# A change to a kernel

A Trainium2 kernel in raw Bass. Each change is traced through the code before it is run; then its result is given, and at the end why.

## The inputs

From the reference program:

~~~python
D_MODEL = 1024
BATCH = 1
SEQ = 512
DEPTH = 1
MOBA_HEADS = 8
MOBA_HEAD_DIM = 64
MOBA_BLOCK = 256
MOBA_TOPK = 3
MOBA_Q_CHUNK = 32
GLA_HEADS = 4
GLA_DK = D_MODEL // 2 // GLA_HEADS
GLA_DV = D_MODEL // GLA_HEADS
GLA_GATE_RANK = 16
GLA_GATE_TAU = 16.0
GLA_CHUNK = 64
T5_BUCKETS = 32
T5_MAX_DIST = 128
D_FF = 4 * D_MODEL
EPS = 1e-6
MOBA_WIDTH = MOBA_HEADS * MOBA_HEAD_DIM
GLA_K_WIDTH = GLA_HEADS * GLA_DK
GLA_V_WIDTH = GLA_HEADS * GLA_DV
IN_SPLIT_SIZES = (MOBA_WIDTH, MOBA_WIDTH, MOBA_WIDTH,
                  GLA_K_WIDTH, GLA_K_WIDTH, GLA_V_WIDTH, GLA_GATE_RANK, GLA_V_WIDTH,
                  D_MODEL, D_MODEL)
IN_SPLIT_POINTS = tuple(sum(IN_SPLIT_SIZES[:i + 1]) for i in range(len(IN_SPLIT_SIZES) - 1))
D_IN = sum(IN_SPLIT_SIZES)
DEPTH_2 = 2
FOX_HEADS = 8
FOX_HEAD_DIM = 64
FOX_WIDTH = FOX_HEADS * FOX_HEAD_DIM
RET_HEADS = 4
RET_HEAD_DIM = 128
RET_WIDTH = RET_HEADS * RET_HEAD_DIM
MIX_WIDTH = FOX_WIDTH + RET_WIDTH
D_FF_2 = 4 * D_MODEL
def setup_inputs(seed=0):
    out = dict(first_inputs(seed))
    for name, value in second_inputs(seed + 1).items():
        if name != "x":
            out[name + "_2"] = value
    return out
def setup_inputs(seed=0):
    import zlib
    import numpy as np
    out = dict(_drawn_inputs(seed))
    spreads = {}
    factors = {'moba_q_norm_g': 8.0,
     'moba_k_norm_g': 8.0,
     'gla_gate_bias': 3.581,
     'gla_out_norm_g': 3.25,
     'ret_gn_g_2': 8.0}
    for name, (base, spread) in spreads.items():
        noise = np.random.default_rng([zlib.crc32(name.encode()), seed]).standard_normal(out[name].shape)
        drawn = base * np.exp(spread * noise) if base else spread * noise
        out[name] = jnp.asarray(drawn.astype(out[name].dtype))
    for name, factor in factors.items():
        out[name] = (out[name] * factor).astype(out[name].dtype)
    return out
~~~

## The kernel

This version passes the check below. Parts that the changes do not touch are left out, as marked.

~~~python
from contextlib import ExitStack
import numpy as np
import concourse.bass as bass
from concourse import mybir
F32 = mybir.dt.float32
F32R = mybir.dt.float32r
BF16 = mybir.dt.bfloat16
U32 = mybir.dt.uint32
ALU = mybir.AluOpType
ACT = mybir.ActivationFunctionType
AX = mybir.AxisListType
KB = 1024
S = 512
NEG = -1.0e30
C_ID, C_BLK, C_GM, C_CM, C_COS, C_SIN, C_DEC, C_OH, C_END = 0, 128, 256, 384, 512, 1024, 1536, 3584, 4224
V_G1, V_G2, V_MQ, V_MK, V_GB, V_GO, V_LN1G, V_LN1B, V_LN2G, V_LN2B, V_RG, V_BF, V_T5, V_END = (
    0, 8, 16, 17, 18, 22, 24, 40, 56, 72, 88, 96, 98, 106)
def constants():
    c = np.zeros((128, C_END), np.float32)
# ... lines 20 to 26 stand in the diff
    c[:, C_COS:C_COS + S] = np.cos(ang)
    c[:, C_SIN:C_SIN + S] = np.sin(ang) * np.where(p < 64, 1.0, -1.0)[:, None]
    d = (np.arange(S)[None, :] - p[:, None]).astype(np.float64)
    for h in range(4):
        lg = np.log(1.0 - 2.0 ** (-5.0 - h))
        c[:, C_DEC + S * h:C_DEC + S * h + S] = np.where(d >= 0, np.exp(lg * np.maximum(d, 0)), 0.0)
    dist = 511 - np.arange(639)
    large = 16 + (np.log(np.maximum(dist, 1) / 16.0) / np.log(8.0) * 16).astype(np.int64)
    bucket = np.where(dist < 16, np.maximum(dist, 0), np.minimum(large, 31))
    row = np.where(dist < 0, 32, bucket)
    c[row, C_OH + np.arange(639)] = 1.0
    return c
def flat(ws):
    out = []
    for w in ws:
        if w is None:
            continue
        if isinstance(w, list):
            out += flat(w)
        else:
            out.append(w)
    return out
class Sem:
    def __init__(self, handle):
        self.h, self.n = handle, 0
class Queue:
    def __init__(self, sem):
        self.sem, self.ops, self.seen = sem, [], {}
    def op(self, fn, *waits, sem=None, inc=1, signal=True):
        need = {}
        for s, v in flat(waits):
            if v > self.seen.get(s, 0):
                need[s] = max(need.get(s, 0), v)
        self.seen.update(need)
        s = (sem or self.sem) if signal else None
        if s:
            s.n += inc
        self.ops.append((list(need.items()), fn, s, inc))
        return (s, s.n) if s else None
# ... lines 66 to 72 left out
def build(nc, xT, w_in, gate_up, w_bm, w_bg, w_out, w_up, w_down, w_in2, w_out2, w_ff1, w_ff2,
          consts, params, out, vrev, cneg):
    ctx = ExitStack()
    with ctx:
        base = -(-nc.sbuf_base // 64) * 64
        def at(name, off_kb, shape, dt=F32):
            return nc.alloc_sbuf_tensor_at(name, shape, dt, offset=base + int(off_kb * KB))
        def sem(name):
            return Sem(ctx.enter_context(nc.semaphore(name)))
        PE, V, A, G, SP = (Queue(sem(n)) for n in ("s_pe", "s_dve", "s_act", "s_pool", "s_sp"))
# ... lines 83 to 93 left out
        g0 = 112
# ... lines 95 to 97 left out
        onev = at("onev", g0 + 2, [128, 128])
        prm = at("prm", g0 + 2.5, [128, V_END])
# ... lines 100 to 104 left out
        tB = at("tB", g0 + 7, [128, S])
        accq = at("accq", g0 + 9, [128, S])
        g0 -= 1
        H = at("H", g0 + 12, [128, 8, S])
        ident, blk = cst[:, 0:128], cst[:, 128:256]
# ... lines 110 to 112 left out
        banks = [ctx.enter_context(nc.psum_tensor(f"ps{i}", [128, 512], F32)) for i in range(8)]
        free = [None] * 8
# ... lines 115 to 117 left out
        def slab(src, k0, k1, c0, c1, kind):
            v = src.rearrange("(k p) c -> p k c", p=128)[:, k0:k1, c0:c1]
            nk, ncol = k1 - k0, c1 - c0
            cuts = {"T": [(0, nk, j, min(j + 128, ncol)) for j in range(0, ncol, 128)],
# ... lines 122 to 127 left out
        def pair_cols(src, j):
            v = src.rearrange("(k p) c -> p k c", p=128)
# ... lines 130 to 133 left out
        def cols(src, c0, c1, k0=0, k1=8):
            for c in range(c0, c1, 256):
                slab(src, k0, k1, c, min(c + 256, c1), "T")
        def values(src, c0, c1):
            for c in range(c0, c1, 512):
                for k in (0, 4):
                    slab(src, k, k + 4, c, c + 512, "V")
# ... lines 141 to 180 left out
        def load_slab():
# ... lines 182 to 185 left out
            for part, (v, nk, ncol, o) in enumerate(slabs[n]):
                if n == 0 and part:
                    t_x.append(load_x(0))
# ... lines 189 to 206 left out
        def prepare():
# ... lines 208 to 212 left out
            n, part, (k0, k1, c0, c1), last = pieces[i]
            _, nk, ncol, o = slabs[n][part]
            src = stage[n % 2][:, o:o + nk * ncol].rearrange("p (k c) -> p k c", k=nk)[:, k0:k1, c0:c1]
# ... lines 216 to 222 left out
            t_hi = A.op(lambda e: e.activation(hi, src, ACT.Copy), st_landed[n, part], w_free[u], sem=s_whi)
            t_lo = V.op(lambda e: e.tensor_tensor(lo, src, hi.bitcast(F32), ALU.subtract),
# ... lines 225 to 228 left out
            if last:
# ... lines 230 to 242 left out
        def product(o, w, k, c, x, kx, first, last, *waits, tok=slice(0, S), t_x=None):
            hi, lo, t_hi, t_lo = w
            PE.op(lambda e: e.matmul(o, hi[:, k, c], x.hi[:, kx, tok], start=first, stop=False),
                  t_hi, t_x or x.t[kx], list(waits), signal=False)
            PE.op(lambda e: e.matmul(o, hi[:, k, c], x.lo[:, kx, tok], start=False, stop=False), signal=False)
            return PE.op(lambda e: e.matmul(o, lo[:, k, c], x.hi[:, kx, tok], start=False, stop=last),
                         t_lo, sem=s_wpe, signal=last)
# ... lines 250 to 253 left out
        def gemm(x, nk, evac, more=0):
            i, w = piece(more=more)
            width = w[0].shape[2]
            for c0 in range(0, width, 128):
# ... lines 258 to 260 left out
                for k in range(nk):
                    t = product(o, w, k, slice(c0, c0 + m), x, k, k == 0, k == nk - 1, free[b] if k == 0 else None)
# ... lines 263 to 266 left out
        def gemm_thin(x, dst, wait):
            i, (w, _, t_hi, t_lo) = piece()
            n, b = w.shape[2], next_bank()
            m = n - 32
            for k in range(8):
                for v in (x.hi, x.lo):
                    last = k == 7 and v is x.lo
                    t = PE.op(lambda e, k=k, v=v, last=last: e.matmul(
                        banks[b][0:n, :], w[:, k, :], v[:, k, :], start=(k == 0 and v is x.hi), stop=last),
                        t_hi, t_lo, x.t[k], free[b] if k == 0 else None, sem=s_wpe, signal=last)
# ... lines 277 to 280 left out
            free[b] = V.op(lambda e: e.tensor_tensor(dst, dst, banks[b][0:m, :], ALU.add), t)
            return free[b]
        def gemm_pair(x, evac0, evac1, order=range(8), between=None):
            two = [(piece(), next_bank()) for _ in range(2)]
            for n, k in enumerate(order):
                for (i, w), b in two:
                    t = product(banks[b][:, :], w, k, slice(0, 128), x, k, n == 0, n == 7, free[b] if n == 0 else None)
# ... lines 288 to 296 left out
        def gemm_tok(x, evac):
            first = state["bank"]
            for q in range(4):
                i, (hi, lo, t_hi, t_lo) = piece()
                for n in range(4):
                    b = (first + n) % 4
                    for k in range(2):
                        kk = 2 * q + k
                        sl = slice(128 * n, 128 * n + 128)
# ... lines 306 to 319 left out
        background, pace = [], [0.0, 0.0]
# ... lines 321 to 330 left out
        def tick():
# ... lines 332 to 336 left out
            pace[1] += pace[0]
            while pace[1] >= 1.0:
                pace[1] -= 1.0
                step_background()
        def later(*what):
            for f in what:
                for _ in range(3):
                    yield
                f()
        def spaced(what, n):
            for f in what:
                for _ in range(n):
                    yield
# ... lines 350 to 353 left out
        def split(x, k, src, t_src, sc=None, after=None):
            hi, lo = x.hi[:, k, :], x.lo[:, k, :]
            if sc is None:
                t1 = A.op(lambda e: e.activation(hi, src, ACT.Copy), t_src, x.free, after)
                t2 = V.op(lambda e: e.tensor_tensor(lo, src, hi.bitcast(F32), ALU.subtract), t1, t_src, x.free, after)
            else:
                t1 = A.op(lambda e: e.activation(hi, src, ACT.Copy, scale=sc), t_src, x.free, after)
                t2 = V.op(lambda e: e.scalar_tensor_tensor(out=lo, in0=src, scalar=sc, in1=hi.bitcast(F32),
                                                           op0=ALU.mult, op1=ALU.subtract), t1, t_src, x.free, after)
            x.t[k] = [t1, t2]
            return [t1, t2]
# ... lines 365 to 369 left out
        t_prm = A.op(lambda e: e.dma_start(prm[:, :], params), sem=s_c[4], inc=16)
        t_x = []
        load_slab()
        t_x += [load_x(k) for k in (1, 2, 3)]
# ... lines 374 to 376 left out
        c3 = V.op(lambda e: e.memset(onev[:, :], 1.0 / 256))
# ... lines 378 to 384 left out
        gup = at("gup", g0 + 92, [16, 512])
        t_gup = A.op(lambda e: e.dma_start(gup[:, :], gate_up), sem=s_c[7], inc=16)
# ... lines 387 to 389 left out
        sq = [at("sq0", g0 + 80, [128, S]), at("sq1", g0 + 82, [128, S])]
        sq_free, rb_free = [None, None], [None]
        lhs = at("t5col", g0 + 72, [33, 128])
        t5 = bass.AP(tensor=prm[:, :].tensor, offset=V_T5, ap=[[V_END, 33], [1, 8], [0, 16]])
        t_l = V.op(lambda e: e.tensor_copy(lhs[:, :].rearrange("p (h c) -> p h c", h=8), t5), t_prm)
        t_acc = None
        for k in range(8):
            split(P, k, H[:, k, :], [t_x[k // 2], t_prm], prm[:, V_G1 + k:V_G1 + k + 1])
            if k == 0:
                prepare()
            t_s = A.op(lambda e, k=k: e.activation(sq[k % 2][:, :], H[:, k, :], ACT.Square), t_x[k // 2], sq_free[k % 2])
            if k == 0:
                t_acc = V.op(lambda e: e.tensor_copy(accq[:, :], sq[0][:, :]), t_s, done(PE))
            else:
                t_acc = V.op(lambda e, k=k: e.tensor_tensor(accq[:, :], accq[:, :], sq[k % 2][:, :], ALU.add),
                             t_s, t_acc)
            sq_free[k % 2] = t_acc
        t_xread = [t_s, t_acc, P.t[7]]
        t_maskf = V.op(lambda e: e.tensor_copy(maskf[:, :], cm2[:, 128:256]), t_cm2)
        c8 = V.op(lambda e: e.tensor_copy(gmask[:, :], cm2[:, 0:128]), t_cm2)
        c9 = V.op(lambda e: e.tensor_scalar(mqs, prm[:, V_MQ:V_MQ + 1], 0.125, None, ALU.mult), t_prm)
        t_const = [c9, t_prm, t_cst]
        def rms_scale(t_acc, rb_use=None):
            t_m = PE.op(lambda e: e.matmul(banks[4][:, :], onec[:, :], accq[:, :], start=True, stop=True),
                        t_acc, free[4], t_const)
            t = A.op(lambda e: e.activation(tB[:, :], banks[4][:, :], ACT.Ln, bias=epsc), t_m, rb_free[0], t_const)
            free[4] = t
            t = A.op(lambda e: e.activation(rB[:, :], tB[:, :], ACT.Exp, scale=-0.5), t, rb_use)
# ... lines 418 to 420 left out
        def first_scale():
# ... lines 422 to 425 left out
            t = A.op(lambda e: e.activation(rcol[:, 4:8], banks[5][:, 0:4], ACT.Ln, bias=epsc), t_m)
            free[5] = t
            t_rtok.append(A.op(lambda e: e.activation(rtok, rcol[:, 4:8], ACT.Exp, scale=-0.5), t))
# ... lines 429 to 438 left out
        gqk = at("gqk", 80, [128, 8, S])
        gv = at("gv", 96, [128, 4, 1024])
        nm, sm, ri = stat[:, 0:32], stat[:, 32:64], stat[:, 64:96]
        def t5_bias():
            rev = at("rev", g0 + 69, [128, 640])
            t = []
            for b, c in ((6, 0), (7, 320)):
                t_m = PE.op(lambda e, b=b, c=c: e.matmul(banks[b][:, 0:320], lhs[:, :], oh[:, c:c + 320], start=True,
                                                         stop=True), t_l, t_oh, free[b])
                t.append(V.op(lambda e, b=b, c=c: e.tensor_copy(rev[:, c:c + 320], banks[b][:, 0:320]), t_m))
                free[b] = t[-1]
            many = bass.AP(tensor=rev[:, :].tensor, offset=0, ap=[[640, 128], [0, 8], [1, 640]])
# ... lines 451 to 453 left out
        def load_E(h, *waits):
            src = bass.AP(tensor=vrev.tensor, offset=vrev.offset + 127 + h * 128 * 640, ap=[[639, 128], [1, S]])
            t_E[h] = G.op(lambda e: e.dma_start(Eb[h % 2][:, :], src), list(waits), sem=s_E[h % 2], inc=16)
        def to_sb(dst, t_r):
            def f(o, t, dst=dst):
                return V.op(lambda e: e.tensor_tensor(dst, o, rB[0:o.shape[0], :], ALU.mult), t, t_r)
            return f
        def hp(h):
            return slice(64 * (h % 2), 64 * (h % 2) + 64)
        s_dup = [[sem(f"s_dup{p}{i}") for i in range(2)] for p in range(2)]
        class Heads:
            def __init__(self, ring):
                self.ring, self.t, self.last_score = ring, {}, {}
            def ready(self, h):
# ... lines 468 to 476 left out
            def queries(self, j, src, t, sc, *waits):
                wait = [self.room(j), list(waits)]
                ts = []
                for h in (2 * j, 2 * j + 1):
                    qs, r, other = self.tiles(h)[0], hp(h), hp(h + 1)
                    hi, x = qs[r, :], src[r, :]
                    t1 = A.op(lambda e, hi=hi, x=x: e.activation(hi, x, ACT.Copy, scale=sc), t, wait)
                    t2 = V.op(lambda e, hi=hi, x=x, qs=qs, other=other: e.scalar_tensor_tensor(
                        out=qs[other, :], in0=x, scalar=sc, in1=hi.bitcast(F32), op0=ALU.mult, op1=ALU.subtract), t1, t)
                    self.t.setdefault(h, []).append([t1, t2])
                    ts += [t1, t2]
                return ts
            def keys(self, j, src, t, *waits):
                wait = [self.room(j), list(waits)]
                ts = []
                for h in (2 * j, 2 * j + 1):
                    _, kh, kl = self.tiles(h)
                    r, other, s = hp(h), hp(h + 1), s_dup[j % 2][h % 2]
                    hi, lo, x = kh[r, :], kl[r, :], src[r, :]
                    t1 = A.op(lambda e, hi=hi, x=x: e.activation(hi, x, ACT.Copy), t, wait)
                    t2 = V.op(lambda e, hi=hi, lo=lo, x=x: e.tensor_tensor(lo, x, hi.bitcast(F32), ALU.subtract), t1, t)
                    G.op(lambda e, hi=hi, kh=kh, other=other: e.dma_start(kh[other, :], hi), t1, wait, sem=s, inc=16)
                    t3 = G.op(lambda e, lo=lo, kl=kl, other=other: e.dma_start(kl[other, :], lo), t2, wait, sem=s, inc=16)
                    self.t.setdefault(h, []).append([t1, t2, t3])
                    ts += [t1, t2]
# ... lines 502 to 507 left out
        def qk_square(heads, m, t_in):
            v, s = val[m % 2], sq[m % 2]
            t = A.op(lambda e: e.activation(s[:, :], v[:, :], ACT.Square), t_in, sq_free[m % 2])
            after_ticks(7, lambda: qk_mean(heads, m, t))
        def qk_mean(heads, m, t):
            s = sq[m % 2]
# ... lines 514 to 516 left out
            t = PE.op(lambda e: e.matmul(banks[b][:, :], blk, s[:, :], start=True, stop=True), t, free[b], t_const)
            sq_free[m % 2] = free[b] = t
            owed.append(lambda: qk_scale(heads, m, t, b))
            after_ticks(2, settle)
        def qk_scale(heads, m, t, b):
            j, v, s = m // 2, val[m % 2], sq[m % 2]
            t = A.op(lambda e: e.activation(tB[:, :], banks[b][:, :], ACT.Ln, bias=epsc), t, rb_free[0])
            free[b] = t
            t = A.op(lambda e: e.activation(s[:, :], tB[:, :], ACT.Exp, scale=-0.5), t)
            rb_free[0] = t
            gain = prm[:, V_MK:V_MK + 1] if m % 2 else mqs
            t = V.op(lambda e: e.scalar_tensor_tensor(out=v[:, :], in0=v[:, :], scalar=gain, in1=s[:, :],
                                                      op0=ALU.mult, op1=ALU.mult), t)
            sq_free[m % 2] = t
# ... lines 531 to 534 left out
        def softmax_heads(heads, vv, t_v, bias_of, finished):
# ... lines 536 to 540 left out
            def scores(n):
# ... lines 542 to 545 left out
                bias, t_b = biases[n]
# ... lines 547 to 553 left out
                t = V.op(lambda e: e.tensor_tensor_reduce(p[:, 0:w], banks[sb][:, 0:w], bias, -1.0, 3.0e38,
                                                          ALU.add, ALU.min, nm[:, c:c + 1]), t, t_b, pS_free[n % len(pS)])
                free[sb] = bias_read[n % 2] = bias_done[n] = t
                t_max[n] = t
            def exponentials(n):
# ... lines 559 to 561 left out
                t_exp[n] = A.op(lambda e: e.activation(p[:, 0:w], p[:, 0:w], ACT.Exp, bias=nm[:, c:c + 1], scale=-1.0,
# ... lines 563 to 566 left out
            def normalise(n):
                if 0 <= n < 32:
                    w, p = 128 * (n % 4 + 1), pS[n % len(pS)]
                    t_norm[n] = A.op(lambda e: e.activation(p[:, 0:w], p[:, 0:w], ACT.Copy, scale=ri[:, n:n + 1]), t_ri[n])
            def turn(n):
# ... lines 572 to 574 left out
                for j in range(i + 1):
                    t2 = PE.op(lambda e, j=j: e.transpose(banks[6][:, 128 * j:128 * j + 128],
                                                          p[:, 128 * j:128 * j + 128], ident), t, free[6])
                pS_free[n % len(pS)] = t2
                hi, lo = (x[:, i:4 * i + 1:3, :] for x in (hi_T, lo_T))
                src = banks[6][:, 0:w].rearrange("p (j q) -> p j q", j=i + 1)
                t = A.op(lambda e: e.activation(hi, src, ACT.Copy), t2, PT_free[0])
                t2 = V.op(lambda e: e.tensor_tensor(lo, src, hi.bitcast(F32), ALU.subtract), t, t2)
                free[6] = [t, t2]
                t_pt.setdefault(h, []).append([t, t2])
            def weigh(h):
                o = banks[7][:, :]
                for j in range(4):
                    for x in (hi_T, lo_T):
                        last = j == 3 and x is lo_T
                        t = PE.op(lambda e, j=j, x=x, last=last: e.matmul(
                            o[:, 128 * j:S], vv[:, j, h, :], x[:, 4 * j:3 * j + 4, :].rearrange("p b c -> p (b c)"),
                            start=(j == 0 and x is hi_T), stop=last), t_pt[h], t_v, free[7], signal=last)
                PT_free[0] = free[7] = t
                def end():
                    free[7] = finished(h, o, t)
                owed.append(end)
            bias_for(0)
            bias_for(1)
            for n in range(-3, 32):
                while not heads.ready((n + 3) // 4):
                    yield
# ... lines 602 to 605 left out
                yield
# ... lines 607 to 613 left out
                yield
            settle()
            yield
            weigh(7)
            yield
            settle()
        def split_values(vv, b, o, t, sc, *waits):
            o8 = o.rearrange("p (h d) -> p h d", h=8)
            hi, lo = vv[:, b, :, 0:64], vv[:, b, :, 64:128]
            t1 = A.op(lambda e: e.activation(hi, o8, ACT.Copy, scale=sc), t, list(waits))
            t2 = V.op(lambda e: e.scalar_tensor_tensor(out=lo, in0=o8, scalar=sc, in1=hi.bitcast(F32),
                                                       op0=ALU.mult, op1=ALU.subtract), t1, t)
            return [t1, t2]
        def both_halves(dst, o, t, *waits):
            t1 = A.op(lambda e: e.activation(dst, o[64:128, :], ACT.Copy), t, list(waits))
            return V.op(lambda e: e.tensor_tensor(dst, o[0:64, :], dst, ALU.add), t1, t)
# ... lines 630 to 634 left out
        def ev_val(m):
            def ev(o, t):
                t1 = V.op(lambda e: e.tensor_tensor(val[m % 2][:, :], o, rB[:, :], ALU.mult),
# ... lines 638 to 655 left out
            return ym_t[h // 2]
        def moba_bias(h, i):
            if i == 1 and 1 <= h < 7:
                load_E(h + 1, bias_done[4 * h - 1])
            return Eb[h % 2][:, 128 * (3 - i):S], t_E[h]
        background.append(softmax_heads(moba, vv, t_mv, moba_bias, moba_done))
        glow = at("glow", g0 + 94, [16, 512])
        t_glow = []
        pace[0] = 0.42
        t_gqk = [None] * 8
        def ev_gqk(j):
            def ev(o, t):
                t_gqk[j] = to_sb(gqk[:, j, :], t_rB)(o, t)
                return t_gqk[j]
            return ev
        for ev in (ev_val(2), ev_val(3), ev_gqk(0), ev_gqk(1), ev_val(4), ev_val(5), ev_gqk(2), ev_gqk(3),
                   ev_gqk(4), ev_val(6), ev_val(7), ev_gqk(5), ev_gqk(6), ev_gqk(7)):
            gemm(P, 8, ev)
        t_gv = []
        for half in range(2):
            def ev_gv(b, o, t, half=half):
                t_gv.append(V.op(lambda e: e.tensor_scalar(gv[:, b, 512 * half:512 * half + 512], o, rtok[:, b:b + 1],
                                                           None, ALU.mult), t, t_rtok))
                return t_gv[-1]
            gemm_tok(P, ev_gv)
        finish_background()
        t = gemm_thin(P, glow[:, :], None)
        t_glow.append(V.op(lambda e: e.tensor_tensor(glow[:, :], glow[:, :], rB[0:16, :], ALU.mult), t, t_rB))
        t_moba = [ym_t, PT_free, pS_free, free[4:8]]
        go = at("go", g0 + 28, [128, 8, S])
        gm = at("gm", g0 + 44, [128, 8, S])
        on = at("on", g0 + 60, [128, 8, S])
        Sst = at("Sst", g0 + 12, [128, 8, 256])
        b16 = at("b16", g0 + 20, [128, S])
        tm1 = at("tm1", g0 + 22, [128, S])
        tm2 = at("tm2", g0 + 24, [128, S])
        rst = at("rst", g0 + 26, [128, S])
        kiv = at("kiv", g0 + 76, [128, S])
        kdT = at("kdT", g0 + 78, [128, 4, 128])
        AT = at("AT", g0 + 10, [128, 4, 128])
        tg0 = V.op(lambda e: e.memset(rst[:, :], 1.0), t_moba)
        tg0 = V.op(lambda e: e.memset(rst[:, 0:S:64], 0.0), tg0)
        tg1 = V.op(lambda e: e.memset(AT[:, :, :], 0.0), t_moba, t_rB, t_rtok)
        t_on = [None] * 4
        def log_sigmoid(z, bias, n, t, w_a, w_b, dst_a, dst_b):
            t1 = A.op(lambda e: e.activation(dst_a, z, ACT.Abs, bias=bias), t, w_a)
            t1 = A.op(lambda e: e.activation(dst_a, dst_a, ACT.Exp, scale=-1.0), t1)
            t1 = A.op(lambda e: e.activation(dst_a, dst_a, ACT.Ln, bias=1.0), t1)
# ... lines 704 to 810 stand in the diff
                t_go[j] = V.op(lambda e: e.tensor_tensor(go[:, j, :], o, rB[:, :], ALU.mult), t, t_rB, t_moba)
                return t_go[j]
            gemm(P, 8, ev)
        for j in range(8):
            def ev(o, t, j=j):
                t_gm[j] = V.op(lambda e: e.tensor_tensor(gm[:, j, :], o, rB[:, :], ALU.mult), t, t_rB, t_moba)
                return t_gm[j]
            gemm(P, 8, ev)
        finish_background()
        t_gg = [None] * 8
        gh = at("gh", g0 + 12, [128, 8, S])
        def gate_output(j):
            s = sq[j % 2]
            t = A.op(lambda e: e.activation(s[:, :], go[:, j, :], ACT.Sigmoid), t_go[j], sq_free[j % 2])
            t = V.op(lambda e: e.tensor_tensor(s[:, :], go[:, j, :], s[:, :], ALU.mult), t)
            t = V.op(lambda e: e.tensor_tensor(go[:, j, :], on[:, j, :], s[:, :], ALU.mult), t, t_on)
            sq_free[j % 2] = t
            t_go[j] = t
        def sigmoid_of(x, j, ts):
            ts[j] = A.op(lambda e: e.activation(x[:, j, :], x[:, j, :], ACT.Sigmoid), ts[j])
        t_gla = done(PE, V, A)
        for j in range(4):
            split(Q, j, ym[:, j, :], [ym_t[j], t_on, t_gla])
        background.append(spaced([lambda j=j: gate_output(j) for j in range(8)], 3))
        background.append(spaced([lambda j=j: sigmoid_of(gm, j, t_gm) for j in range(8)], 3))
        pace[0] = 1.0
        for j in range(8):
            def ev(o, t, j=j):
                t_gg[j] = V.op(lambda e: e.tensor_tensor(gh[:, j, :], o, rB[:, :], ALU.mult), t, t_gla)
                return t_gg[j]
            gemm(P, 8, ev)
        finish_background()
        background.append(spaced([lambda j=j: sigmoid_of(gh, j, t_gg) for j in range(8)], 1))
        background.append(spaced([lambda j=j: split(P, j, go[:, j, :], t_go[j]) for j in range(8)], 2))
        xr = at("xr", g0 + 60, [128, 8, S])
        t_x = SP.op(lambda e: e.dma_start(xr[:, :, :], xv),
                    done(PE, V, A), sem=s_c[10], inc=16)
        jj = [0]
        def ev_bm(o, t):
            j = jj[0]
            jj[0] += 1
            t_gm[j] = V.op(lambda e: e.tensor_tensor(gm[:, j, :], o, gm[:, j, :], ALU.mult), t, t_gm[j])
            return t_gm[j]
        for _ in range(4):
            gemm(Q, 4, ev_bm)
        finish_background()
        for j in range(8):
            def ev(o, t, j=j):
                t1 = V.op(lambda e: e.tensor_tensor(gh[:, j, :], o, gh[:, j, :], ALU.mult), t, t_gg[j])
                t2 = V.op(lambda e: e.tensor_tensor(gh[:, j, :], gh[:, j, :], gm[:, j, :], ALU.add), t1, t_gm[j])
                t_gg[j] = t2
# ... lines 862 to 866 left out
        for j in range(8):
            def ev(o, t, j=j):
                t_h[j] = V.op(lambda e: e.tensor_tensor(H[:, j, :], o, xr[:, j, :], ALU.add), t, t_x, Q.t[j])
                return t_h[j]
            gemm(Q, 8, ev)
            split(P, j, H[:, j, :], t_h[j], prm[:, V_G2 + j:V_G2 + j + 1])
            s = sq[j % 2]
            t_s = A.op(lambda e, j=j, s=s: e.activation(s[:, :], H[:, j, :], ACT.Square), t_h[j], sq_free[j % 2])
            if j == 0:
                t_acc = V.op(lambda e: e.tensor_copy(accq[:, :], sq[0][:, :]), t_s, done(PE))
            else:
                t_acc = V.op(lambda e, s=s: e.tensor_tensor(accq[:, :], accq[:, :], s[:, :], ALU.add), t_s, t_acc)
            sq_free[j % 2] = t_acc
        rl = [at("rl0", g0 + 28, [128, S]), at("rl1", g0 + 30, [128, S])]
        fq2 = [at("f0", g0 + 32, [128, S]), at("f1", g0 + 34, [128, S])]
        def hidden(scale_tok=None):
            t_start = done(PE, V, A)
            rl_free, f_free = [t_start, t_start], [t_start, t_start]
            def up(j, o, t):
# ... lines 886 to 888 left out
                else:
                    t_r = V.op(lambda e: e.scalar_tensor_tensor(out=r[:, :], in0=o, scalar=0.0, in1=rB[:, :],
                                                                op0=ALU.max, op1=ALU.mult),
# ... lines 892 to 897 left out
        def ff(up, first, begun, whole):
            for g in range(4):
                for j in range(begun if g == 0 else 0, 8):
                    gemm(P, 8, lambda o, t, j=j: up(j, o, t))
                for j in range(whole if g == 3 else 8):
                    def ev(o, t, j=j, g=g):
                        if first and g == 0:
                            t_h[j] = V.op(lambda e: e.scalar_tensor_tensor(
                                out=H[:, j, :], in0=H[:, j, :], scalar=first, in1=o, op0=ALU.mult, op1=ALU.add),
                                t, t_h[j])
                        else:
                            t_h[j] = V.op(lambda e: e.tensor_tensor(H[:, j, :], H[:, j, :], o, ALU.add), t, t_h[j])
# ... lines 910 to 913 left out
                    if g == 3:
                        yield j
# ... lines 916 to 920 left out
        for j in (6, 7):
            def ev(o, t, j=j):
                t_h[j] = V.op(lambda e: e.tensor_tensor(H[:, j, :], H[:, j, :], o, ALU.add), t, t_h[j])
# ... lines 924 to 926 left out
        alpha = float(4 ** 0.25)
# ... lines 928 to 932 left out
        halves = (slice(0, 256), slice(256, 512))
        class Norm:
# ... lines 935 to 938 left out
            def tile(self, j):
                if j == 0:
                    self.acc = V.op(lambda e: e.tensor_copy(accq[:, :], H[:, 0, :]), t_h[0], self.start)
                else:
                    self.acc = V.op(lambda e: e.tensor_tensor(accq[:, :], accq[:, :], H[:, j, :], ALU.add),
                                    t_h[j], self.acc)
                if j == 1:
                    background.append(spaced([self.centre], 3))
                    pace[0] = 1.0
                for k in {2: (0,), 3: (1, 2), 4: (3, 4)}.get(j, ()):
                    self.deviate(k, slice(0, S))
            def centre(self):
                t = PE.op(lambda e: e.matmul(banks[4][:, :], onec[:, :], accq[:, :], start=True, stop=True),
                          self.acc, free[4])
                self.t_c = free[4] = A.op(lambda e: e.activation(cB[:, :], banks[4][:, :], ACT.Copy, scale=4.0),
                                          t, self.start)
                self.acc = [self.acc, t]
            def deviate(self, k, sl):
                t = V.op(lambda e: e.tensor_tensor(d8[:, k, sl], H[:, k, sl], cB[:, sl], ALU.subtract),
# ... lines 958 to 962 left out
                s = sq[k % 2]
                t = A.op(lambda e: e.activation(s[:, sl], d8[:, k, sl], ACT.Square), t, sq_free[k % 2])
                self.d[k] = [self.d[k], t]
                self.pending.append((k, sl, s, t))
                if len(self.pending) > 1:
                    self.add()
            def add(self):
                while self.pending:
                    k, sl, s, t = self.pending.pop(0)
                    self.acc2 = V.op(lambda e, sl=sl, s=s: e.tensor_tensor(acc2[:, sl], acc2[:, sl], s[:, sl], ALU.add),
                                     t, self.acc2)
                    sq_free[k % 2] = self.acc2
            def late(self, j, sl):
                self.acc = V.op(lambda e: e.tensor_tensor(accq[:, sl], accq[:, sl], H[:, j, sl], ALU.add),
                                t_h[j], self.acc)
                self.deviate(j, sl)
        class Half:
# ... lines 980 to 982 left out
            def mean(self):
# ... lines 984 to 986 left out
                self.t_m = free[4] = A.op(lambda e: e.activation(muB[:, sl], banks[4][:, sl], ACT.Copy), t, n.start)
                t = V.op(lambda e: e.tensor_tensor(qB[:, sl], muB[:, sl], cB[:, sl], ALU.subtract), self.t_m, n.start)
                self.q = A.op(lambda e: e.activation(qB[:, sl], qB[:, sl], ACT.Square), t)
            def minus(self, *ks):
                sl = self.sl
                for k in ks:
                    self.y[k] = V.op(lambda e, k=k: e.tensor_tensor(d8[:, k, sl], H[:, k, sl], muB[:, sl], ALU.subtract),
                                     self.t_m, t_h[k], self.n.d[k])
            def scale(self):
# ... lines 996 to 998 left out
                t = V.op(lambda e: e.tensor_tensor(qB[:, sl], banks[5][:, sl], qB[:, sl], ALU.subtract), t, self.q)
                free[5] = t
                t = A.op(lambda e: e.activation(tB[:, sl], qB[:, sl], ACT.Ln, bias=eps5), t, rb_free[0])
                self.r = A.op(lambda e: e.activation(rB[:, sl], tB[:, sl], ACT.Exp, scale=-0.5), t, n.start)
            def times(self, *ks):
                sl = self.sl
                for k in ks:
                    t = V.op(lambda e, k=k: e.tensor_tensor(d8[:, k, sl], d8[:, k, sl], rB[:, sl], ALU.mult),
                             self.r, self.y[k])
                    g, b = (prm[:, v + k:v + k + 1] for v in (self.vg, self.vb))
                    self.fin[k] = A.op(lambda e, k=k, g=g, b=b: e.activation(H[:, k, sl], d8[:, k, sl], ACT.Identity,
                                                                             bias=b, scale=g), t)
                    if self.keep:
                        self.sub[k] = A.op(lambda e, k=k: e.activation(P.hi[:, k, sl], H[:, k, sl], ACT.Copy),
                                           self.fin[k], P.free)
            def lows(self, *ks):
                sl = self.sl
                for k in ks if self.keep else ():
                    t = V.op(lambda e, k=k: e.tensor_tensor(P.lo[:, k, sl], H[:, k, sl], P.hi[:, k, sl].bitcast(F32),
                                                            ALU.subtract), self.sub[k])
                    self.sub[k] = [self.sub[k], t]
        def last_three(norm, scale, vg, vb, nxt, out_half=None, last_wide=False):
            tail = [piece(1) for _ in range(3)]
            low = [next_bank() for _ in range(3)]
            high = [next_bank(), 6, 7]
            A_, B_ = (Half(norm, sl, vg, vb, nxt is not None) for sl in halves)
            def part(p, hf, ks, then=True):
                sl, (i, w), b = halves[hf], tail[p], (low, high)[hf][p]
                for k in ks:
                    t = product(banks[b][:, sl], w, k, slice(0, 128), Q, k, k == 0, k == 7, free[b], tok=sl)
# ... lines 1029 to 1031 left out
                if scale:
                    t1 = V.op(lambda e: e.scalar_tensor_tensor(out=H[:, j, sl], in0=H[:, j, sl], scalar=scale,
                                                               in1=banks[b][:, sl], op0=ALU.mult, op1=ALU.add),
                              t, t_h[j])
                else:
                    t1 = V.op(lambda e: e.tensor_tensor(H[:, j, sl], H[:, j, sl], banks[b][:, sl], ALU.add),
# ... lines 1038 to 1051 left out
            norm.add()
# ... lines 1053 to 1056 left out
            A_.scale()
# ... lines 1058 to 1066 left out
            norm.add()
            if nxt:
                two = [(piece(1), next_bank()) for _ in range(3)]
            def head(half, ks):
                for k in ks if nxt else ():
                    for (i, w), b in two:
                        t = product(banks[b][:, half.sl], w, k, slice(0, 128), P, k, k == 0, k == 7, free[b],
                                    tok=half.sl, t_x=half.sub[k])
                        if k == 7 and half is B_:
# ... lines 1076 to 1084 left out
            B_.scale()
# ... lines 1086 to 1109 left out
            sq_free[:] = [norm.acc2, norm.acc2]
            if nxt:
                t = head(B_, range(8))
                for (_, b), ev in zip(two, nxt):
# ... lines 1114 to 1116 left out
        pS = [at(f"x_pS{i}", g0 + 12 + 2 * i, [128, S]) for i in range(2)] + [rB, tB]
# ... lines 1118 to 1135 left out
        parked = bass.AP(tensor=vrev.tensor, offset=vrev.offset, ap=[[S, 128], [128 * S, 8], [1, S]])
        def decay(h):
            return dec[:, h - 1, :] if h else accq[:, :]
        for L in range(2):
            t_ph = done(V, A, PE)
            s_l = [sem(f"s_L{L}_{i}") for i in range(5)]
            s_cb = [sem(f"s_cb{L}_{i}") for i in range(2)]
# ... lines 1143 to 1159 left out
            def ev_fl(o, t, L=L):
                t3, t2 = log_sigmoid(o, prm[0:8, V_BF + L:V_BF + L + 1], 8, t, t_ph, t_ph, lsg, lsb)
# ... lines 1162 to 1183 left out
            def load_cb(h, L=L):
                src = cneg[L][h:h + 1, :]
# ... lines 1186 to 1220 left out
            def ev_r(j):
                def ev(o, t):
                    sc = 1.0 if j < 4 else float(128 ** -0.5)
                    t1 = V.op(lambda e: e.scalar_tensor_tensor(out=rdst(j), in0=o, scalar=sc, in1=tab[:, 0, :],
                                                               op0=ALU.mult, op1=ALU.mult), t, t_tab, t_ph, Q.free)
                    t2 = V.op(lambda e: e.scalar_tensor_tensor(out=rb[0:64, :], in0=o[64:128, :], scalar=sc,
                                                               in1=tab[64:128, 1, :], op0=ALU.mult, op1=ALU.mult),
                              r_free[0])
                    t3 = V.op(lambda e: e.scalar_tensor_tensor(out=rb[64:128, :], in0=o[0:64, :], scalar=sc,
# ... lines 1230 to 1263 left out
            def retention():
                it_free, norm = t_fox, iter(())
                for h in range(4):
# ... lines 1267 to 1288 left out
                    t_o = A.op(lambda e, h=h: e.activation(yr[:, h, :], banks[6][:, :], ACT.Copy), t, t_fox)
# ... lines 1290 to 1313 left out
            t_s = [A.op(lambda e, j=j: e.activation(sg[:, j, :], rg[:, j, :], ACT.Sigmoid), t_rg[j], t_fox)
                   for j in range(4)]
            t_s = [V.op(lambda e, j=j: e.tensor_tensor(sg[:, j, :], sg[:, j, :], yr[:, j, :], ALU.mult), t_s[j], t_y[j])
# ... lines 1317 to 1356 left out
        def _(e):
# ... lines 1358 to 1360 left out
        def _(e):
            G.run(e)
        @block.scalar
        def _(e):
            A.run(e)
        @block.vector
        def _(e):
            V.run(e)
        @block.tensor
        def _(e):
            PE.run(e)
def kernel(**inputs):
# ... lines 1373 to 1379 left out
    prm = _np.zeros((128, V_END), _np.float32)
    prm[:, V_G1:V_G1 + 8] = column(a["norm1_g"][0])
    prm[:, V_G2:V_G2 + 8] = column(a["norm2_g"][0])
    for at, name in ((V_MQ, "moba_q_norm_g"), (V_MK, "moba_k_norm_g")):
# ... lines 1384 to 1387 left out
    for at, name in ((V_LN1G, "ln1_g_2"), (V_LN1B, "ln1_b_2"), (V_LN2G, "ln2_g_2"), (V_LN2B, "ln2_b_2")):
# ... lines 1389 to 1404 left out
    vrev = nc.dram_tensor("vrev", (8, 128, 640), _mybir.dt.float32, kind="Internal").ap()
    cneg = nc.dram_tensor("cneg", (2, 8, 512), _mybir.dt.float32, kind="Internal").ap()
# ... lines 1407 to 1411 left out
~~~

## The check

Each version is built for the chip and then run in the instruction-level simulator with its race detector on. The run must end, and the outputs must be finite and agree with the reference within bounds. A version can fail by a data race, a semaphore race, a deadlock, NaN or inf, wrong values, a read of memory that it has not written, or a refusal by the build. The simulator fills memory that was never written with NaN and refuses most reads of bytes that still belong to an earlier tile. The race detector takes semaphore waits and drains, with what follows from them, as order. Queue order serves between TensorE's matmuls and transposes, except in the row-tile case below; on another engine it does not order a compute instruction's write after an earlier compute instruction's read, whatever the distance. It also counts as data races, when nothing orders them, two engines on one PSUM bank and 32-partition quadrant, reads included; two matmuls from different row tiles of one tiling mode into one bank and quadrant; and two Pool instructions in which different Q7 cores both read or both write the same 16 partitions, the cores being counted from each operand's start partition. A wait on an engine's compute instruction covers its earlier compute instructions. Most reads of SBUF or PSUM bytes last written under another tensor's name are refused, padding included.

## Change 1, to the kernel above

~~~diff
--- before.py
+++ after.py
@@ -20,7 +20,7 @@
     p = np.arange(128)
     c[:, C_ID:C_ID + 128] = np.eye(128)
     c[:, C_BLK:C_BLK + 128] = (p[:, None] // 64 == p[None, :] // 64) / 64.0
-    c[:, C_GM:C_GM + 128] = (p[:, None] // 64 == p[None, :] // 64) & (p[:, None] <= p[None, :])
+    c[:, C_GM:C_GM + 128] = p[:, None] <= p[None, :]
     c[:, C_CM:C_CM + 128] = np.where(p[None, :] <= p[:, None], 0.0, NEG)
     inv = (np.float32(10000.0) ** (-np.arange(64, dtype=np.float32) / np.float32(64))).astype(np.float32)
     ang = inv[p % 64][:, None] * np.arange(S, dtype=np.float32)[None, :]
@@ -704,107 +704,121 @@
             t2 = V.op(lambda e: e.tensor_scalar(dst_b, z, bias, 0.0, ALU.add, ALU.min), t, t1, w_b)
             t3 = V.op(lambda e: e.tensor_tensor(dst_a, dst_b, dst_a, ALU.subtract), t2)
             return t3, t2
+        gst = at("gst", g0 + 78 - 0.25, [128, 8])
+        gd, ge = gst[:, 0:3], gst[:, 4:7]
+        rd = dict.fromkeys(("scan", "exp", "kiv", "AT", "kdT", "T", "e"), [tg0, tg1])
+        def gates(hd):
+            qd, kt = gqk[:, hd, :], gqk[:, 4 + hd, :]
+            t = PE.op(lambda e: e.matmul(banks[4][:, :], gup[:, 128 * hd:128 * hd + 128], glow[:, :],
+                                         start=True, stop=True), t_gup, t_glow, free[4])
+            bias = prm[:, V_GB + hd:V_GB + hd + 1]
+            t, t_z = log_sigmoid(banks[4][:, :], bias, 128, t, [rd["scan"], t_moba], [rd["exp"], t_moba],
+                                 tm1[:, :], tm2[:, :])
+            free[4] = t_z
+            t_b = rd["scan"] = V.op(lambda e: e.tensor_tensor_scan(b16[:, :], rst[:, :], tm1[:, :], 0.0, ALU.mult, ALU.add),
+                                    t, tg0, rd["exp"])
+            first, second = (bass.AP(tensor=b16[:, :].tensor, offset=o, ap=[[S, 128], [128, 3]]) for o in (128 + 63, 127))
+            t_g = V.op(lambda e: e.tensor_tensor(gd, first, second, ALU.add), t_b, rd["e"])
+            half = bass.AP(tensor=b16[:, :].tensor, offset=0, ap=[[S, 128], [128, 4], [1, 64]])
+            end = bass.AP(tensor=b16[:, :].tensor, offset=63, ap=[[S, 128], [128, 4], [0, 64]])
+            to = tm1[:, :].rearrange("p (n a c) -> p n a c", a=2, c=64)
+            t_x = V.op(lambda e: e.tensor_tensor(to[:, :, 0, :], half, end, ALU.subtract), t_b)
+            t_x = V.op(lambda e: e.tensor_copy(to[:, :, 1, :], b16[:, :].rearrange("p (n a c) -> p n a c", a=2, c=64)[:, :, 1, :]),
+                       t_x)
+            t_e = A.op(lambda e: e.activation(tm2[:, :], tm1[:, :], ACT.Exp, scale=1.0 / 16), t_x)
+            t_n = A.op(lambda e: e.activation(kiv[:, :], tm1[:, :], ACT.Exp, scale=-1.0 / 16), t_x, rd["kiv"])
+            rd["scan"] = t_n
+            rd["e"] = t_ge = A.op(lambda e: e.activation(ge, gd, ACT.Exp, scale=1.0 / 16), t_g, rd["T"])
+            t_q = rd["exp"] = V.op(lambda e: e.scalar_tensor_tensor(out=qd, in0=qd, scalar=float(128 ** -0.5),
+                                                                    in1=tm2[:, :], op0=ALU.mult, op1=ALU.mult),
+                                   t_e, t_gqk[hd])
+            t_k = V.op(lambda e: e.tensor_tensor(kiv[:, :], kiv[:, :], kt, ALU.mult), t_n, t_gqk[4 + hd])
+            return t_q, t_k, t_ge
         def gla():
-            last = [tg0, tg1]
+            ready = gates(0)
+            for _ in range(7):
+                yield
             for hd in range(4):
-                qd, kt = gqk[:, hd, :], gqk[:, 4 + hd, :]
-                t = PE.op(lambda e, hd=hd: e.matmul(banks[4][:, :], gup[:, 128 * hd:128 * hd + 128], glow[:, :],
-                                                    start=True, stop=True), t_gup, t_glow, free[4])
-                bias = prm[:, V_GB + hd:V_GB + hd + 1]
-                t, t_z = log_sigmoid(banks[4][:, :], bias, 128, t, [last, t_moba], [last, t_moba],
-                                     tm1[:, :], tm2[:, :])
-                free[4] = t_z
-                t_b = V.op(lambda e: e.tensor_tensor_scan(b16[:, :], rst[:, :], tm1[:, :], 0.0, ALU.mult, ALU.add),
-                           t, tg0, last)
-                t_e = A.op(lambda e: e.activation(tm2[:, :], b16[:, :], ACT.Exp, scale=1.0 / 16), t_b)
-                t_n = A.op(lambda e: e.activation(kiv[:, :], b16[:, :], ACT.Exp, scale=-1.0 / 16), t_b, last)
-                t_q = V.op(lambda e, qd=qd: e.scalar_tensor_tensor(out=qd, in0=qd, scalar=float(128 ** -0.5),
-                                                                   in1=tm2[:, :], op0=ALU.mult, op1=ALU.mult),
-                           t_e, t_gqk[hd])
-                t_ki = V.op(lambda e, kt=kt: e.tensor_tensor(kiv[:, :], kiv[:, :], kt, ALU.mult), t_n, t_gqk[4 + hd])
-                b3 = b16[:, :].rearrange("p (n c) -> p n c", c=64)
-                bl = bass.AP(tensor=b16[:, :].tensor, offset=63, ap=[[S, 128], [64, 8], [0, 64]])
-                t_d = V.op(lambda e: e.tensor_tensor(tm1[:, :].rearrange("p (n c) -> p n c", c=64), b3, bl,
-                                                     ALU.subtract), t_b)
-                t_d = A.op(lambda e: e.activation(tm1[:, :], tm1[:, :], ACT.Exp, scale=-1.0 / 16), t_d)
-                t_d = V.op(lambda e, kt=kt: e.tensor_tensor(tm1[:, :], tm1[:, :], kt, ALU.mult), t_d)
-                yield
-                for _ in range(7):
-                    yield
+                qd = gqk[:, hd, :]
+                t_q, t_k, t_ge = ready
                 for i in range(4):
                     sl = slice(128 * i, 128 * i + 128)
                     t = PE.op(lambda e, sl=sl, qd=qd: e.matmul(banks[4][:, sl], kiv[:, sl], qd[:, sl],
-                                                               start=True, stop=True), t_q, t_ki, free[4])
+                                                               start=True, stop=True), t_q, t_k, free[4])
                 gmb = bass.AP(tensor=gmask[:, :].tensor, offset=0, ap=[[128, 128], [0, 4], [1, 128]])
                 t_at = V.op(lambda e: e.copy_predicated(AT[:, :, :], gmb, banks[4][:, :].rearrange(
-                    "p (i c) -> p i c", i=4)), t, last, t_const)
+                    "p (i c) -> p i c", i=4)), t, rd["AT"], t_const)
                 free[4] = t_at
-                for i in range(4):
+                for i in range(3):
                     t = PE.op(lambda e, i=i: e.transpose(banks[5][:, 128 * i:128 * i + 128],
-                                                         tm1[:, 128 * i:128 * i + 128], ident), t_d, free[5])
-                t_kd = A.op(lambda e: e.activation(kdT[:, :, :], banks[5][:, :].rearrange("p (i d) -> p i d", i=4),
-                                                   ACT.Copy), t, last)
+                                                         kiv[:, 128 * i:128 * i + 128], ident), free[5])
+                rd["kiv"] = t
+                t_kd = A.op(lambda e: e.activation(kdT[:, 0:3, :], banks[5][:, 0:384].rearrange("p (i d) -> p i d", i=3),
+                                                   ACT.Copy), t, rd["kdT"])
                 free[5] = t_kd
                 yield
                 yield
-                t_s, t_sq = None, []
-                for n in range(7):
-                    r = slice(64 * (n % 2), 64 * (n % 2) + 64)
-                    b = 4 + n % 2
-                    t = PE.op(lambda e, n=n, r=r, b=b, hd=hd: e.matmul(
-                        banks[b][:, 0:256], kdT[r, n // 2, :], gv[r, n // 2, 256 * hd:256 * hd + 256],
+                if hd < 3:
+                    ready = gates(hd + 1)
+                t_T = [None] * 4
+                for n in range(3):
+                    b = 5 - n % 2
+                    t = PE.op(lambda e, n=n, b=b, hd=hd: e.matmul(
+                        banks[b][:, 0:256], kdT[:, n, :], gv[:, n, 256 * hd:256 * hd + 256],
                         start=True, stop=True), t_kd, t_gv, free[b])
+                    src = banks[b][:, 0:256]
+                    if n:
+                        t = V.op(lambda e, n=n, b=b: e.tensor_tensor(Sst[:, 4 + n, :], Sst[:, n, :], banks[b][:, 0:256],
+                                                                     ALU.add), t, t_T[n], rd["T"])
+                        free[b] = t
+                        src = Sst[:, 4 + n, :]
+                    t_T[n + 1] = A.op(lambda e, n=n, src=src: e.activation(Sst[:, n + 1, :], src, ACT.Copy,
+                                                                           scale=ge[:, n:n + 1]), t, t_ge, rd["T"])
                     if n == 0:
-                        t_s = V.op(lambda e, b=b: e.tensor_copy(Sst[:, 1, :], banks[b][:, 0:256]), t, last)
-                    else:
-                        t_s = V.op(lambda e, n=n, b=b: e.scalar_tensor_tensor(
-                            out=Sst[:, n + 1, :], in0=Sst[:, n, :], scalar=tm2[:, 64 * n + 63:64 * n + 64],
-                            in1=banks[b][:, 0:256], op0=ALU.mult, op1=ALU.add), t, t_s)
-                    free[b] = t_s
-                    if n % 2:
-                        yield
+                        free[b] = t_T[1]
+                    yield
+                rd["kdT"] = t_T[3]
                 yield
+                t_sq = []
                 for vh in range(2):
                     b = 6 + vh
-                    if vh:
-                        yield
                     for i in range(4):
                         PE.op(lambda e, i=i, b=b, vh=vh, hd=hd: e.matmul(
                             banks[b][:, 128 * i:128 * i + 128],
                             gv[:, i, 256 * hd + 128 * vh:256 * hd + 128 * vh + 128], AT[:, i, :],
                             start=(i == 0), stop=False, skip_group_check=True), t_at, t_gv, free[b], signal=False)
-                    for n in range(1, 8):
+                    for n in range(1, 4):
                         t = PE.op(lambda e, n=n, b=b, vh=vh, qd=qd: e.matmul(
-                            banks[b][:, 64 * n:64 * n + 64], Sst[:, n, 128 * vh:128 * vh + 128],
-                            qd[:, 64 * n:64 * n + 64], start=False, stop=(n == 7), skip_group_check=True), t_s)
+                            banks[b][:, 128 * n:128 * n + 128], Sst[:, n, 128 * vh:128 * vh + 128],
+                            qd[:, 128 * n:128 * n + 128], start=False, stop=(n == 3), skip_group_check=True), t_T[n])
                     o = on[:, 2 * hd + vh, :]
                     t_o = V.op(lambda e, b=b, o=o: e.tensor_copy(o, banks[b][:, :]), t, t_moba)
                     free[b] = t_o
-                    t_l = t
-                    last = [t_l, t_o]
                     tt = A.op(lambda e, o=o, vh=vh: e.activation(sq[vh][:, :], o, ACT.Square), t_o, sq_free[vh])
                     t_sq.append(tt)
+                    yield
+                rd["AT"] = rd["T"] = t
                 yield
                 yield
                 t = V.op(lambda e: e.tensor_tensor(sq[0][:, :], sq[0][:, :], sq[1][:, :], ALU.add), t_sq)
                 sq_free[1] = t
                 yield
-                sq_free[0] = tp = PE.op(lambda e: e.matmul(banks[5][:, :], onev[:, :], sq[0][:, :], start=True,
-                                                           stop=True), t, free[5], t_const)
+                yield
+                tp = PE.op(lambda e: e.matmul(banks[5][:, :], onev[:, :], sq[0][:, :], start=True,
+                                              stop=True), t, free[5], t_const)
                 t = A.op(lambda e: e.activation(tB[:, :], banks[5][:, :], ACT.Ln, bias=epsc), tp, rb_free[0])
                 free[5] = t
-                t = A.op(lambda e: e.activation(tm1[:, :], tB[:, :], ACT.Exp, scale=-0.5), t, last)
+                t = A.op(lambda e: e.activation(sq[0][:, :], tB[:, :], ACT.Exp, scale=-0.5), t)
                 rb_free[0] = t
                 for vh in range(2):
                     o = on[:, 2 * hd + vh, :]
                     t2 = V.op(lambda e, o=o, vh=vh: e.scalar_tensor_tensor(
-                        out=o, in0=o, scalar=prm[:, V_GO + vh:V_GO + vh + 1], in1=tm1[:, :],
+                        out=o, in0=o, scalar=prm[:, V_GO + vh:V_GO + vh + 1], in1=sq[0][:, :],
                         op0=ALU.mult, op1=ALU.mult), t)
-                t_on[hd] = t2
-                last = [last, t2, t_s, t_at]
+                t_on[hd] = sq_free[0] = t2
                 yield
         background.append(gla())
-        pace[0] = 0.70
+        pace[0] = 0.52
         t_go, t_gm = [None] * 8, [None] * 8
         for j in range(8):
             def ev(o, t, j=j):
~~~

### Trace

1. Hunks in order.
- Constants: the `C_GM` mask becomes `p[:, None] <= p[None, :]`, one 128-wide triangle instead of two 64-wide blocks; `gmask` holds it.
- New tensor `gst` at `g0 + 78 - 0.25`, [128, 8], with views `gd` (columns 0:3) and `ge` (columns 4:7). A dict `rd` replaces `last`.
- New `gates(hd)`: bank 4, `tm1`, `tm2`, `b16`, `kiv`, `gd`, `ge`, `gqk`.
- `gla`: `gates(0)` first, later heads prefetched; four 128-wide score products; three transposes of `kiv` into bank 5; `kdT[:, 0:3]`; three state steps in `Sst` 1..3 and 5..6, banks 5 and 4.
- Output: inter-chunk matmuls are 128 wide for n = 1..3, banks 6 and 7. The norm scale goes into `sq[0]` instead of `tm1`.
- `pace[0]` goes from 0.70 to 0.52.

2. Algebra. `rst` is still zero at multiples of 64, so `b16` restarts each 64 columns. For the first half of a 128 chunk, `tm1` = b − b[63]; for the second half, `tm1` = b. That is the log decay relative to the chunk's middle. `tm2` carries exp(c/16), `kiv` carries exp(−c/16), so a kept product s ≤ t has exp((c_t − c_s)/16) ≤ 1. The triangle mask keeps exactly these. Exponents span 64 steps, as in the old code. The algebra of the scores holds.

3. State. `gd` adds offsets 191, 319, 447 to 127, 255, 383. For n = 0 that is the second half of chunk 0 plus the first half of chunk 1, the distance from middle to middle. `Sst[1] = U0*ge[0]`, `Sst[5] = Sst[1]+U1`, `Sst[2] = Sst[5]*ge[1]`, `Sst[6] = Sst[2]+U2`, `Sst[3] = Sst[6]*ge[2]`. Reads use n = 1..3. Correct, with slots at most 6 of 8.

4. Placement of `gst`. In units of KiB from `g0`, which no printed line changes between the two allocations: `kiv = at("kiv", g0 + 76, [128, S])` takes 512 × 4 = 2048 bytes, so 76 to 78. `gst` starts at 77.75, byte 1792 of `kiv`, and takes 32 bytes. It covers `kiv` columns 448 to 455: `gd` is columns 448..450, `ge` is columns 452..454. Is the tail of `kiv` unused? No: `activation(kiv[:, :], tm1[:, :], ACT.Exp, scale=-1.0 / 16)` writes all 512 columns, and the score loop at i = 3 reads `kiv[:, 384:512]`. The overlap is live.

5. Order on those bytes in `gates(0)`. The Vector engine writes `gd` at `t_g`, then makes two `t_x` operations. ScalarE runs `t_e`, then `t_n` (waits the last `t_x`, and so covers `t_g`), then `t_ge`. The write of `gd` and the later write of `kiv` are therefore ordered, with `kiv` last.

6. `t_ge` is `activation(ge, gd, ..., scale=1.0 / 16), t_g, rd["T"]`. Its waits are `t_g` and, for head 0, `[tg0, tg1]`, all Vector tokens. Nothing waits on ScalarE's own `t_n`. Yet it reads columns 448..450 that `t_n` has just written. Every dependent ScalarE chain in `log_sigmoid` passes its own token on; here the read follows an unawaited write on the same engine. For ScalarE the Trainium skill reports that an accumulator output used as the next operation's `scale` operand is read stale without a semaphore. So this is an unordered pair. The same read also takes bytes last written under the name `kiv`, which is refused as well.

7. A cross-engine pair on the same bytes: `t_k = V.op(... tensor_tensor(kiv[:, :], kiv[:, :], kt, ALU.mult), t_n, t_gqk[4 + hd])`. It reads and writes columns 452..454 and waits only `t_n`. `t_ge` writes these columns after `t_n` on ScalarE, and neither waits for the other. No token of `t_ge` reaches the Vector engine before `t_k`, since `t_q` waits `t_e`, which is earlier. This is a data race on any schedule in the detector's sense.

8. Even with some accidental order, values suffer: if `t_k` lands last, `ge` becomes data multiplied by k; if `t_ge` lands last, three keys of chunk 3 are replaced by decays. Nothing rescues the overlap.

9. Remaining places. `kiv` transposes wait only `free[5]`, but the TensorE queue has already waited `t_k` for the scores, so the read is covered. The next `gates` rewrites `kiv` behind `rd["kiv"]`, the last transpose, which covers the score matmuls too. `tm1` waits `t_n`; `b16` waits `t_q`, which covers earlier Vector reads. These close.

10. `kdT` is rewritten after `t_T[3]`, which waits the Vector add of n = 2, which waits its matmul. The `Sst` writes wait `rd["T"]`, the last output matmul; that matmul waited every `t_T`, so the reads by ScalarE of slots 5 and 6 are covered. These close through the chain.

11. `sq[0]` as scale: its rewrite waits the Ln, which waits `tp`, the matmul that read it; `sq_free[0] = t2` guards the next Square. Bank 4 and bank 5 pass through `free[]` at each change of hands. No cycle appears: `gates(hd + 1)` waits only on operations issued earlier.

12. Weighing. The sole fault found is the overlap of `gst` with `kiv` columns 448..455, and it is certain at head 0. It is met first at `t_ge`: an unordered read of `t_n`'s write, joined by the unordered pair `t_ge` and `t_k`. The refusal for another name's bytes sits on the same instruction and is the close alternative; with the order missing at that same access, a data race is the likelier first report.

Verdict before the run: it fails with a data race (chance of passing: 3 in 100).

### Result

The version failed with a data race.

~~~text
RaceCondition: Single-core race (core 0)
READ(gst_127) without proper synchronization with prior op WRITE(kiv_124) which is Activation instruction #210, but this READ is only synchronized with Activation instructions through #208.
Prior Instruction I-1593 : ACT Activation out=[dt.float32@kiv_124_set:[[512, 128], [1, 512]]] in=[dt.float32@tm1_121_set:[[512, 128], [1, 512]], 0, -0.0625, 0] func=ActivationFunctionType.Exp  update:S[s_act]++1
Current Instruction I-1594 : ACT Activation out=[dt.float32@gst_127_set+4:[[8, 128], [1, 3]]] in=[dt.float32@gst_127_set:[[8, 128], [1, 3]], 0, 0.0625, 0] func=ActivationFunctionType.Exp  update:S[s_act]++1
~~~

## Trying a fix

Steps 4 to 6: `gst_127` overlaps `kiv_124`; I-1594 reads `gd` where Activation #210 wrote, synchronized only through #208. A repair supplies separate bytes: `kdT`'s unused fourth slot. Columns per head also stop prefetched `gates(hd + 1)` overwriting `ge` before head `hd` scales its states.

~~~diff
--- before.py
+++ after.py
@@ -705,9 +705,9 @@
             t3 = V.op(lambda e: e.tensor_tensor(dst_a, dst_b, dst_a, ALU.subtract), t2)
             return t3, t2
-        gst = at("gst", g0 + 78 - 0.25, [128, 8])
-        gd, ge = gst[:, 0:3], gst[:, 4:7]
+        gst = at("gst", g0 + 80 - 0.25, [128, 32])
         rd = dict.fromkeys(("scan", "exp", "kiv", "AT", "kdT", "T", "e"), [tg0, tg1])
         def gates(hd):
             qd, kt = gqk[:, hd, :], gqk[:, 4 + hd, :]
+            gd, ge = gst[:, 8 * hd:8 * hd + 3], gst[:, 8 * hd + 4:8 * hd + 7]
             t = PE.op(lambda e: e.matmul(banks[4][:, :], gup[:, 128 * hd:128 * hd + 128], glow[:, :],
                                          start=True, stop=True), t_gup, t_glow, free[4])
@@ -742,4 +742,5 @@
                 qd = gqk[:, hd, :]
                 t_q, t_k, t_ge = ready
+                ge = gst[:, 8 * hd + 4:8 * hd + 7]
                 for i in range(4):
                     sl = slice(128 * i, 128 * i + 128)
@@ -773,5 +774,5 @@
                         free[b] = t
                         src = Sst[:, 4 + n, :]
-                    t_T[n + 1] = A.op(lambda e, n=n, src=src: e.activation(Sst[:, n + 1, :], src, ACT.Copy,
+                    t_T[n + 1] = A.op(lambda e, n=n, src=src, ge=ge: e.activation(Sst[:, n + 1, :], src, ACT.Copy,
                                                                            scale=ge[:, n:n + 1]), t, t_ge, rd["T"])
                     if n == 0:
~~~

The 128 bytes of `gst` run from 79.75 to 79.875 KiB, while `kdT[:, 0:3]` ends at 79.5 and `sq0` starts at 80. Each head's `gd` and `ge` are written once, and `ge=ge` binds the right view in the deferred call. The remaining risk is an earlier or later tenant of these bytes in left-out lines; `tg0` and `done` likely order those, so a pass is expected. Chance of passing: 86 in 100.

The patched version passed the check.

The run confirms that `gst` can lie in the fourth slot of `kdT` with neither a race nor a refused read. The patched version was not run on a chip. The patch cures the overlap with `kiv` and keeps the prefetch; `gst` takes 96 bytes per partition more than in change 1, from bytes that `kdT` no longer uses. For `gst`, the waits `rd["e"]` of `t_g` and `rd["T"]` of `t_ge` become surplus. The columns per head were not tested alone. The order against other tenants of these bytes rests partly on left-out lines.

## Why change 1 failed

A write and a later read of the same bytes need an order that follows from waits or drains, even on one engine; among compute instructions the check takes queue order only between TensorE's, except in the row-tile case. Before the change the decays were columns of `tm2`, and `last` held the next head back. On a chip, `t_n` is issued over the decay sums before `t_ge` reads them, and whichever of `t_ge` and `t_k` lands last spoils the other's result.

A buffer whose refill is issued ahead of its last reader needs a second copy, or the refill has to be issued behind that reader and ordered after it; here both stand in the ScalarE queue, so a wait on the reader at the refill's old place could never be met. This second fault follows from the code; no run tested it alone. For heads 0 to 2, `rd["T"]` named an earlier point than the scaling that still needed `ge`.

The trace in hindsight. The trace's verdict was right, and steps 4 to 6 decided it. Step 12's "The sole fault found" is incomplete: the single `ge` is also overwritten by the prefetched head. Steps 9 to 11 checked `kiv`, `tm1`, `b16`, `kdT`, `Sst` and `sq[0]` but never `ge`, and step 3's "Correct" holds only if each head still finds its own decays there. The result settles that the race is reported before any refusal over names. The pair `t_ge` with `t_k` in step 7 follows from the code but was not reported.

To carry over. When a small scratch tensor is placed at a hand-written offset, add up its neighbours' bytes. When the next head's preparation is moved ahead of this head's use, check that every tensor it writes, small ones included, has a second copy or that the write is ordered after the last reader.
